# Routing-to-experts hand-over: warm-up matmul operand and count, item count moved ahead of the combine weights, earlier token copy, loop start taken from the register loaded at the top of the layer

A Trainium2 kernel in raw Bass, reviewed for correctness before it was run.

## The reference

~~~python
import jax
import jax.numpy as jnp
from jax import lax
import numpy as np
D_MODEL = 1024
BATCH = 1
SEQ = 256
DEPTH = 2
HEAD_DIM = 64
D_MIX = D_MODEL
A_WIDTH = D_MIX // 4
A_GROUPS = A_WIDTH // HEAD_DIM
CHUNK = 128
B_WIDTH = D_MIX // 2
B_HEADS = B_WIDTH // HEAD_DIM
DILATED_PATTERNS = ((128, 1), (512, 4), (2048, 16))
C_WIDTH = D_MIX - A_WIDTH - B_WIDTH
C_HEADS = C_WIDTH // HEAD_DIM
RET_CHUNK = 128
ROPE_BASE = 10000.0
IN_COLS = 2 * A_WIDTH + 3 * B_WIDTH + 4 * C_WIDTH
N_GROUPS = 4
EXPERTS_PER_GROUP = 4
N_EXPERTS = N_GROUPS * EXPERTS_PER_GROUP
TOP_K_INNER = 2
EXPERT_HIDDEN = D_MODEL // 2
EPS = 1e-6
kernel_name = 'hybrid_gmlp_dilated_retention_hmoe'
def rms_norm(x, g):
    xf = x.astype(jnp.float32)
    y = xf * lax.rsqrt(jnp.mean(xf * xf, axis=-1, keepdims=True) + EPS)
    return (y * g.astype(jnp.float32)).astype(x.dtype)
def causal_spatial_gating(z, ln_g, ln_b, w_s, b_s):
    bsz, seq, _ = z.shape
    u, v = jnp.split(z, 2, axis=-1)
    vf = v.astype(jnp.float32)
    mu = jnp.mean(vf, -1, keepdims=True)
    var = jnp.mean(jnp.square(vf - mu), -1, keepdims=True)
    vn = (vf - mu) * lax.rsqrt(var + EPS) * ln_g.astype(jnp.float32) + ln_b.astype(jnp.float32)
    vn = vn.reshape(bsz, seq // CHUNK, CHUNK, A_GROUPS, HEAD_DIM)
    causal = jnp.tril(jnp.ones((CHUNK, CHUNK), dtype=bool))
    w = jnp.where(causal, w_s.astype(jnp.float32), 0.0)
    s = jnp.einsum('gts,bcsgd->bctgd', w, vn) + b_s.astype(jnp.float32).T[:, :, None]
    return (u.astype(jnp.float32) * s.reshape(bsz, seq, A_WIDTH)).astype(z.dtype)
def dilated_branch(q, k, v, window, dilation):
    bsz, seq, nh, dh = q.shape
    back = window // dilation
    blk = back
    n_str = -(-seq // dilation)
    n_pad = -(-n_str // blk) * blk
    nb = n_pad // blk
    def to_streams(t):
        t = jnp.pad(t, ((0, 0), (0, n_str * dilation - seq), (0, 0), (0, 0)))
        t = t.reshape(bsz, n_str, dilation, nh, dh).transpose(0, 2, 1, 3, 4)
        t = jnp.pad(t, ((0, 0), (0, 0), (0, n_pad - n_str), (0, 0), (0, 0)))
        return t.reshape(bsz, dilation, nb, blk, nh, dh)
    def with_prev(t):
        prev = jnp.pad(t, ((0, 0), (0, 0), (1, 0), (0, 0), (0, 0), (0, 0)))[:, :, :-1]
        return jnp.concatenate([prev, t], axis=3)
    qs = to_streams(q)
    kb = with_prev(to_streams(k))
    vb = with_prev(to_streams(v))
    s = jnp.einsum('brnqhd,brnkhd->brnhqk', qs, kb,
                   preferred_element_type=jnp.float32) * (dh ** -0.5)
    qi = jnp.arange(blk)[:, None]
    ki = jnp.arange(2 * blk)[None, :]
    dist = blk + qi - ki
    band = (dist >= 0) & (dist <= back)
    first = (jnp.arange(nb) == 0)[:, None, None] & (ki < blk)[None]
    valid = band[None] & ~first
    s = jnp.where(valid[None, None, :, None], s, -jnp.inf)
    m = jnp.max(s, -1, keepdims=True)
    p = jnp.exp(s - m)
    l = jnp.sum(p, -1, keepdims=True)
    o = jnp.einsum('brnhqk,brnkhd->brnqhd', p / l, vb.astype(jnp.float32))
    lse = jnp.swapaxes((m + jnp.log(l))[..., 0], -1, -2)
    def from_streams(t):
        t = t.reshape((bsz, dilation, n_pad) + t.shape[4:])[:, :, :n_str]
        t = jnp.swapaxes(t, 1, 2)
        return t.reshape((bsz, n_str * dilation) + t.shape[3:])[:, :seq]
    return from_streams(o), from_streams(lse)
def dilated_attention(q, k, v):
    outs, lses = [], []
    for window, dilation in DILATED_PATTERNS:
        o, lse = dilated_branch(q, k, v, window, dilation)
        outs.append(o)
        lses.append(lse)
    wts = jax.nn.softmax(jnp.stack(lses, 0), axis=0)
    return jnp.einsum('pbsh,pbshd->bshd', wts, jnp.stack(outs, 0))
def rotary(x, pos):
    half = x.shape[-1] // 2
    inv = ROPE_BASE ** (-jnp.arange(half, dtype=jnp.float32) / half)
    ang = pos.astype(jnp.float32)[:, None] * inv[None]
    cos = jnp.cos(ang)[None, :, None, :]
    sin = jnp.sin(ang)[None, :, None, :]
    x1 = x[..., :half].astype(jnp.float32)
    x2 = x[..., half:].astype(jnp.float32)
    return jnp.concatenate([x1 * cos - x2 * sin, x1 * sin + x2 * cos], -1).astype(x.dtype)
def retention(q, k, v):
    bsz, seq, nh, dh = q.shape
    log_g = jnp.log(1.0 - 2.0 ** (-5.0 - jnp.arange(nh, dtype=jnp.float32)))
    c = RET_CHUNK
    nc = seq // c
    def chunks(t):
        return t.astype(jnp.float32).reshape(bsz, nc, c, nh, dh).transpose(1, 0, 3, 2, 4)
    qc, kc, vc = chunks(q), chunks(k * (dh ** -0.5)), chunks(v)
    idx = jnp.arange(c)
    diff = idx[:, None] - idx[None, :]
    decay_in = jnp.where(diff >= 0,
                         jnp.exp(log_g[:, None, None] * jnp.maximum(diff, 0)[None]), 0.0)
    k_decay = jnp.exp(log_g[:, None] * (c - 1 - idx)[None])[..., None]
    q_decay = jnp.exp(log_g[:, None] * (idx + 1)[None])[..., None]
    chunk_decay = jnp.exp(log_g * c)[:, None, None]
    def step(state, xs):
        qi, ki, vi = xs
        inner = jnp.einsum('bhqd,bhkd->bhqk', qi, ki) * decay_in
        o = (jnp.einsum('bhqk,bhkd->bhqd', inner, vi)
             + jnp.einsum('bhqd,bhde->bhqe', qi * q_decay, state))
        state = state * chunk_decay + jnp.einsum('bhkd,bhke->bhde', ki * k_decay, vi)
        return state, o
    state0 = jnp.zeros((bsz, nh, dh, dh), jnp.float32)
    _, o = lax.scan(step, state0, (qc, kc, vc))
    return o.transpose(1, 0, 3, 2, 4).reshape(bsz, seq, nh, dh)
def hier_moe(h, router_g, router_gb, router_e, router_eb, w_gate, w_up, w_down):
    bsz, seq, d = h.shape
    t = h.reshape(-1, d)
    n_tok = t.shape[0]
    g_logits = (t @ router_g).astype(jnp.float32) + router_gb.astype(jnp.float32)
    g_prob = jax.nn.softmax(g_logits, axis=-1)
    g_idx = jnp.argmax(g_logits, axis=-1)
    g_w = jnp.take_along_axis(g_prob, g_idx[:, None], axis=1)
    e_logits = ((t @ router_e).astype(jnp.float32) + router_eb.astype(jnp.float32)
                ).reshape(n_tok, N_GROUPS, EXPERTS_PER_GROUP)
    e_logits = jnp.take_along_axis(e_logits, g_idx[:, None, None], axis=1)[:, 0]
    top_v, top_i = lax.top_k(e_logits, TOP_K_INNER)
    top_w = jax.nn.softmax(top_v, axis=-1) * g_w
    expert_id = g_idx[:, None] * EXPERTS_PER_GROUP + top_i
    combine = jnp.sum(jax.nn.one_hot(expert_id, N_EXPERTS, dtype=jnp.float32)
                      * top_w[..., None], axis=1)
    y = jnp.zeros((n_tok, d), jnp.float32)
    for e in range(N_EXPERTS):
        he = jax.nn.silu(t @ w_gate[e]) * (t @ w_up[e])
        y = y + combine[:, e:e + 1] * (he @ w_down[e]).astype(jnp.float32)
    return y.astype(h.dtype).reshape(bsz, seq, d)
def hybrid_layer(x, norm1, w_in, a_ln_g, a_ln_b, a_ws, a_bs, ret_gn, w_out, norm2,
                 router_g, router_gb, router_e, router_eb, w_gate, w_up, w_down):
    bsz, seq, _ = x.shape
    h = rms_norm(x, norm1)
    z = h @ w_in
    sizes = [2 * A_WIDTH, B_WIDTH, B_WIDTH, B_WIDTH, C_WIDTH, C_WIDTH, C_WIDTH, C_WIDTH]
    za, bq, bk, bv, cq, ck, cv, cg = jnp.split(z, np.cumsum(sizes)[:-1].tolist(), axis=-1)
    def heads(t, n):
        return t.reshape(bsz, seq, n, HEAD_DIM)
    a_out = causal_spatial_gating(jax.nn.gelu(za), a_ln_g, a_ln_b, a_ws, a_bs)
    b_out = dilated_attention(heads(bq, B_HEADS), heads(bk, B_HEADS), heads(bv, B_HEADS))
    b_out = b_out.reshape(bsz, seq, B_WIDTH).astype(x.dtype)
    pos = jnp.arange(seq)
    ro = retention(rotary(heads(cq, C_HEADS), pos), rotary(heads(ck, C_HEADS), pos),
                   heads(cv, C_HEADS))
    mu = jnp.mean(ro, -1, keepdims=True)
    var = jnp.mean(jnp.square(ro - mu), -1, keepdims=True)
    on = ((ro - mu) * lax.rsqrt(var + EPS)).reshape(bsz, seq, C_WIDTH) * ret_gn.astype(jnp.float32)
    c_out = (jax.nn.silu(cg.astype(jnp.float32)) * on).astype(x.dtype)
    x = x + jnp.concatenate([a_out, b_out, c_out], axis=-1) @ w_out
    x = x + hier_moe(rms_norm(x, norm2), router_g, router_gb, router_e, router_eb,
                     w_gate, w_up, w_down)
    return x
def setup_inputs(seed: int = 0) -> dict:
    key = jax.random.key(seed)
    ks = jax.random.split(key, 20)
    L, D = DEPTH, D_MODEL
    def nrm(k, shape, scale):
        return scale * jax.random.normal(k, shape, jnp.float32)
    return {
        'x': nrm(ks[0], (BATCH, SEQ, D), 1.0),
        'norm1': 1.0 + nrm(ks[1], (L, D), 0.05),
        'w_in': nrm(ks[2], (L, D, IN_COLS), D ** -0.5),
        'a_ln_g': 1.0 + nrm(ks[3], (L, A_WIDTH), 0.05),
        'a_ln_b': nrm(ks[4], (L, A_WIDTH), 0.02),
        'a_ws': nrm(ks[5], (L, A_GROUPS, CHUNK, CHUNK), CHUNK ** -0.5),
        'a_bs': 1.0 + nrm(ks[6], (L, A_GROUPS, CHUNK), 0.1),
        'ret_gn': 1.0 + nrm(ks[7], (L, C_WIDTH), 0.05),
        'w_out': nrm(ks[8], (L, D_MIX, D), D_MIX ** -0.5),
        'norm2': 1.0 + nrm(ks[9], (L, D), 0.05),
        'router_g': nrm(ks[10], (L, D, N_GROUPS), D ** -0.5),
        'router_gb': nrm(ks[11], (L, N_GROUPS), 0.01),
        'router_e': nrm(ks[12], (L, D, N_EXPERTS), D ** -0.5),
        'router_eb': nrm(ks[13], (L, N_EXPERTS), 0.01),
        'w_gate': nrm(ks[14], (L, N_EXPERTS, D, EXPERT_HIDDEN), D ** -0.5),
        'w_up': nrm(ks[15], (L, N_EXPERTS, D, EXPERT_HIDDEN), D ** -0.5),
        'w_down': nrm(ks[16], (L, N_EXPERTS, EXPERT_HIDDEN, D), EXPERT_HIDDEN ** -0.5),
        'final_norm': 1.0 + nrm(ks[17], (D,), 0.05),
    }
def reference(x, norm1, w_in, a_ln_g, a_ln_b, a_ws, a_bs, ret_gn, w_out, norm2,
              router_g, router_gb, router_e, router_eb, w_gate, w_up, w_down, final_norm):
    for l in range(DEPTH):
        x = hybrid_layer(x, norm1[l], w_in[l], a_ln_g[l], a_ln_b[l], a_ws[l], a_bs[l],
                         ret_gn[l], w_out[l], norm2[l], router_g[l], router_gb[l],
                         router_e[l], router_eb[l], w_gate[l], w_up[l], w_down[l])
    return rms_norm(x, final_norm)
_drawn_inputs = setup_inputs
def setup_inputs(seed=0):
    import zlib
    import numpy as np
    out = dict(_drawn_inputs(seed))
    spreads = {}
    factors = {'a_ln_b': 4.402, 'router_gb': 2.902}
    for name, (base, spread) in spreads.items():
        noise = np.random.default_rng([zlib.crc32(name.encode()), seed]).standard_normal(out[name].shape)
        drawn = base * np.exp(spread * noise) if base else spread * noise
        out[name] = jnp.asarray(drawn.astype(out[name].dtype))
    for name, factor in factors.items():
        out[name] = (out[name] * factor).astype(out[name].dtype)
    return out
~~~

## The kernel before

This version passed the check below.

Parts that the change does not touch are left out, as marked.

~~~python
import numpy as np
import concourse.bass as bass
from concourse import mybir
from contextlib import ExitStack
F32 = mybir.dt.float32
F32R = mybir.dt.float32r
I32 = mybir.dt.int32
ALU = mybir.AluOpType
ACT = mybir.ActivationFunctionType
AX = mybir.AxisListType
P = 128
D = 1024
SEQ = 256
DEPTH = 2
T = SEQ // P
DC = D // P
HD = 64
COLS = 512
HID = D // 2
HC = HID // P
A_W, B_W, C_W = D // 4, D // 2, D // 4
GROUPS, PER_GROUP = 4, 4
EXPERTS = GROUPS * PER_GROUP
PAIRS = EXPERTS // 2
SLOTS = P // 2
ROUTE = GROUPS + EXPERTS
EPS = 1e-6
NEG = -1e30
ROOT_MAGIC = float(0x5f3759df)
CONST_PARTS = [("ident", P), ("ones", P), ("logc", 3 * P), ("decay", 4 * 2 * P), ("cos", SEQ), ("sin", SEQ), ("swap", P),
# ... lines 31 to 35 left out
CONST_COLS = _n
CONST_FIRST = 2 * P
def constant_table():
# ... lines 39 to 66 left out
    put("slot", np.tile(1 + np.arange(SLOTS), (P, 1)))
    put("prio", np.tile(EXPERTS - np.arange(EXPERTS), (P, 1)))
# ... lines 69 to 75 left out
def hybrid_trunk(nc, x_in, norm1, w_in, a_ln_g, a_ln_b, a_ws, a_bs, ret_gn, w_out, norm2, router_g, router_gb,
                 router_e, router_eb, w_gate, w_up, w_down, final_norm, table, out):
    ctx = ExitStack()
    with ctx:
        ctx.enter_context(nc.allow_non_contiguous_dma("small parameters"))
        def sb(name, shape, dt=F32):
            return ctx.enter_context(nc.sbuf_tensor(name, shape, dt))
        def signal(name, turn, start=0):
            return Signal(ctx.enter_context(nc.semaphore(name)), turn, start)
# ... lines 85 to 163 left out
        psum = ctx.enter_context(nc.psum_tensor("psum", [P, 8, 512], F32))
# ... lines 165 to 210 left out
        VSTEPS, VITEM, GSTEPS = 107, 3, 4
# ... lines 212 to 220 left out
        BQ, BK, ZA, CQK, CVG, BV = range(6)
        PIECE_BANK = (0, 2, 0, 2, 0, 0)
        PIECE_AFTER = {ZA: BQ + 1, CQK: BK + 1, CVG: ZA + 1, BV: CVG + 1}
        PIECE_COL = {BQ: 2 * A_W, BK: 2 * A_W + B_W, CQK: 2 * A_W + 3 * B_W, ZA: 0, BV: 2 * A_W + 2 * B_W,
                     CVG: 2 * A_W + 3 * B_W + 2 * C_W}
        SPLIT = {ZA: 0, CVG: 1, BV: 2, 6: 3, 7: 4}
        HI_BUFFER = {ZA: 0, CVG: 0, BV: 1, 6: 0, 7: 1}
        HI_AFTER = {CVG: ZA + 1, BV: CQK + 1, 6: CVG + 1, 7: BV + 1}
# ... lines 229 to 233 left out
        def _(sp):
            sp.dma_start(x[:], x_in.rearrange("b (t p) d -> p (b t) d", p=P)).then_inc(x_loaded.sem, 16)
            sp.wait_ge(range_zeroed.sem, 1)
            with sp.Fori(0, DEPTH) as l:
                first = sp.value_load(items[0:1, 1:2], min_val=0, max_val=4 * PAIRS * DEPTH)
                def load_piece(j, src):
                    s = j % 2
                    if j < 2:
                        sp.wait_ge(downed.sem, downed.at(first, 0))
                    else:
                        sp.wait_ge(projected.sem, projected.at(l, j - 1))
                    settle(sp)
                    sp.dma_start(piece[s], src).then_inc(piece_loaded[s].sem, 16)
                def load_halves(dst, src, loaded, used, g, q, back=0, halves=(0, 1), experts=(0, 1)):
                    for b in halves:
# ... lines 249 to 273 left out
                for n in range(2):
# ... lines 275 to 277 left out
                    load_halves(gate_w[1], gate_d, gate_loaded[1], None, None, l * PAIRS + 1, experts=(1 - n,))
                sp.wait_ge(items_ready.sem, items_ready.at(l, 1))
                settle(sp)
                last = sp.value_load(items[0:1, 1:2], min_val=PAIRS, max_val=4 * PAIRS * DEPTH)
# ... lines 282 to 308 left out
        def _(pool):
# ... lines 310 to 320 left out
            with pool.Fori(0, DEPTH) as l:
# ... lines 322 to 371 left out
                assert step[0] == GSTEPS, ("GSTEPS", step[0])
            pool.wait_ge(summed.sem, DEPTH + 1)
            pool.wait_ge(mix_params_loaded.sem, 16 * 4 * (DEPTH + 1))
            pool.wait_ge(gain1_loaded.sem, 16 * (DEPTH + 1))
            pool.wait_ge(ws_loaded.sem, 16 * (DEPTH + 1))
            pool.dma_start(za.rearrange("p t n -> p (t n)"),
                           final_norm.rearrange("(a n) -> a n", a=1).to_broadcast([P, D])).then_inc(final_loaded.sem, 16)
        @block.scalar
        def _(act):
# ... lines 381 to 387 left out
            with act.Fori(0, DEPTH) as l:
                def copy_turned(bank, count):
                    t, b = bank // 2, bank % 2
                    act.wait_ge(turned.sem, turned.at(l, count))
# ... lines 392 to 424 left out
                act.wait_ge(gelu_arg.sem, gelu_arg.at(l, 1))
                act.activation(work1[:], work0[:], ACT.Exp, scale=-2.0 * float(np.sqrt(2.0 / np.pi))).then_inc(gelu_exp.sem, 1)
                split_hi(CVG)
                copy_piece(CQK, qkc[:, 0:2, :].rearrange("p c t -> p (c t)"))
# ... lines 429 to 451 left out
                def copy_pick(n, o):
                    act.wait_ge(pick_turned.sem, pick_turned.at(n, 1))
                    act.activation(pickT[:, o].rearrange("p t n -> p (t n)"), psum[:, 6, 0:SEQ], ACT.Copy).then_inc(pickT_ready.sem, 1)
                act.wait_ge(items_ready.sem, items_ready.at(l, 1))
                settle(act)
                first = act.value_load(items[0:1, 0:1], min_val=0, max_val=4 * PAIRS * DEPTH)
                last = act.value_load(items[0:1, 1:2], min_val=PAIRS, max_val=4 * PAIRS * DEPTH)
                copy_pick(first + l, 0)
                def item(g, o):
                    act.wait_ge(gated.sem, gated.at(g, 2))
# ... lines 462 to 465 left out
                    for n in range(2):
                        act.wait_ge(downed.sem, downed.at(g, n + 1))
                        act.activation(y[:, n * COLS:(n + 1) * COLS], psum[:, 2 + n, :], ACT.Copy).then_inc(y_ready.sem, 1)
                with act.Fori(first, last, 2) as g0:
                    for o in range(2):
                        item(act.snap(g0 + o), o)
                act.wait_ge(x_added.sem, x_added.at(last, -1))
                square(0, work0)
        @block.tensor
        def _(pe):
            for used in (gated, upped, downed):
                for _ in range(used.start):
                    pe.nop().then_inc(used.sem, 1)
            ident = C("ident")
            pe.wait_ge(ident_loaded.sem, 16)
            pe.wait_ge(x_loaded.sem, 16)
            pe.wait_ge(range_zeroed.sem, 1)
            with pe.Fori(0, DEPTH) as l:
                prev = pe.value_load(items[0:1, 1:2], min_val=0, max_val=4 * PAIRS * DEPTH)
                def turn(src, t):
                    for b in range(2):
                        for c in range(4 * b, 4 * b + 4):
                            ins = pe.transpose(psum[:, 4 + 2 * t + b, (c % 4) * P:(c % 4 + 1) * P], src[:, t, c::DC], ident)
                        ins.then_inc(turned.sem, 1)
                def keep_warm(n, bank):
                    for _ in range(n):
                        pe.matmul(psum[:, bank, :], ident, C("decay")[:, 0:COLS], start=True, stop=True)
                def piece_arrived(j):
                    pe.wait_ge(piece_loaded[j % 2].sem, piece_loaded[j % 2].at(l, 16 * (j // 2 + 1)))
                def three_products(j, o, t, wait=False):
                    w = piece_hi[HI_BUFFER[j]], piece_lo[j % 2]
                    parts = ((0, 0), (1, 0), (0, 1))
                    for c in range(DC):
                        if wait and c % 4 == 0:
                            if j == 6:
                                pe.wait_ge(piece6_split.sem, piece6_split.at(l, c // 4 + 1))
                            else:
                                pe.wait_ge(piece_split.sem, piece_split.at(l, 2 * min(SPLIT[j], 3) + c // 4 + 1))
                        for n, (a, b) in enumerate(parts):
                            ins = pe.matmul(o, hT_parts[a][:, c, t * P:(t + 1) * P], w[b][:, c, :], start=(c == 0 and n == 0),
                                            stop=(c == DC - 1 and n == len(parts) - 1))
                    return ins
                def project(j, between=None):
                    w, bank = piece[j % 2], PIECE_BANK[j]
                    piece_arrived(j)
                    if j in PIECE_AFTER:
                        pe.wait_ge(proj_copied_a.sem, proj_copied_a.at(l, PIECE_AFTER[j]))
                        pe.wait_ge(proj_copied_d.sem, proj_copied_d.at(l, PIECE_AFTER[j]))
                    if j in (BQ, BK, CQK):
                        for m in range(4):
                            o = psum[:, bank + m // 2, (m % 2) * SEQ:(m % 2 + 1) * SEQ]
                            for c in range(DC):
                                if j == BQ and m == 0:
# ... lines 519 to 522 left out
                    else:
                        pe.wait_ge(hT_split.sem, hT_split.at(l, 1))
                        for t in range(T):
                            if t == 1 and between is not None:
                                between()
                            ins = three_products(j, psum[:, bank + t, :], t, wait=(t == 0))
                        ins.then_inc(projected.sem, 1)
                def score(k):
# ... lines 531 to 536 left out
                    for j in range(4):
                        q, kk = qkb[rows, j, :], qkb[rows, 4 + j, :]
                        pe.matmul(psum[:, 4, j * P:(j + 1) * P], q[:, 0:P], kk[:, 0:P], start=True, stop=True)
                        ins = pe.matmul(psum[:, 5 + j // 2, (j % 2) * SEQ:(j % 2 + 1) * SEQ], q[:, P:SEQ], kk,
                                        start=True, stop=True)
                    ins.then_inc(scored.sem, 1)
                def turn_probs(k):
                    pe.wait_ge(exped.sem, exped.at(l, k + 1))
                    for b in range(3):
                        for j in range(4):
                            ins = pe.transpose(psum[:, 4 + b, j * P:(j + 1) * P], scores[:, j, b * P:(b + 1) * P], ident)
                    ins.then_inc(probs_turned.sem, 1)
                def attend(k, bank):
                    pe.wait_ge(probs_copied_a.sem, probs_copied_a.at(l, k + 1))
                    pe.wait_ge(probs_copied_d.sem, probs_copied_d.at(l, k + 1))
                    for j in range(4):
                        cols = slice((2 * j + k) * HD, (2 * j + k + 1) * HD)
                        pe.matmul(psum[:, bank, j * HD:(j + 1) * HD], probsT[:, k, 0, j], vb[:, 0, cols], start=True, stop=True)
                        o = psum[:, bank, (4 + j) * HD:(5 + j) * HD]
                        pe.matmul(o, probsT[:, k, 1, j], vb[:, 0, cols], start=True, stop=False)
                        ins = pe.matmul(o, probsT[:, k, 2, j], vb[:, 1, cols], start=False, stop=True)
                    ins.then_inc(attended.sem, 1)
                def retain():
                    pe.wait_ge(decayed.sem, decayed.at(l, 1))
                    for j in range(4):
                        v = slice(j * HD, (j + 1) * HD)
                        pe.matmul(psum[:, 2, j * HD:(j + 1) * HD], scores[:, j, 0:P], vgc[:, 0, v], start=True, stop=True)
                        o = psum[:, 2, (4 + j) * HD:(5 + j) * HD]
                        pe.matmul(o, scores[:, j, P:2 * P], vgc[:, 0, v], start=True, stop=False)
                        ins = pe.matmul(o, scores[:, j, 2 * P:3 * P], vgc[:, 1, v], start=False, stop=True)
                    ins.then_inc(retained.sem, 1)
                for t in range(T):
                    pe.wait_ge(x_added.sem, x_added.at(prev, t - 1))
                    turn(x, t)
                pe.wait_ge(spread_ready.sem, spread_ready.at(l, 1))
                pe.matmul(psum[:, 3, 0:SEQ], C("ones"), spread, start=True, stop=True).then_inc(rstd_spread.sem, 1)
                project(BQ)
                pe.wait_ge(const_loaded.sem, 16)
                pe.wait_ge(ws_loaded.sem, ws_loaded.at(l, 16))
                for g in range(4):
                    ins = pe.transpose(psum[:, 7, g * P:(g + 1) * P], ws[:, g, :], ident)
                ins.then_inc(ws_turned.sem, 1)
                project(BK)
# ... lines 580 to 586 left out
                for n in range(2):
                    ins = pe.matmul(psum[:, 2 + n, :], C("swap"), qkc[:, 2 * n:2 * n + 2, :].rearrange("p c t -> p (c t)"),
                                    start=True, stop=True)
                ins.then_inc(swapped.sem, 1)
                project(CVG)
# ... lines 592 to 594 left out
                for c in range(2):
                    if c == 1:
                        pe.wait_ge(probs_copied_a.sem, probs_copied_a.at(l, 2))
                    for tile in range(2):
                        for j in range(2):
                            rows = slice(HD * j, HD * (j + 1))
                            q, kk = rot[rows, c, :], rot[rows, 2 + c, :]
                            bank = (2, 3, 6, 7)[2 * c + j]
                            ins = pe.matmul(psum[:, bank, 0:SEQ] if tile == 0 else psum[:, bank, SEQ:SEQ + P],
                                            kk[:, tile * P:(tile + 1) * P], q[:, tile * P:], start=True, stop=True)
                ins.then_inc(inner_ready.sem, 1)
                project(BV, retain)
                pe.wait_ge(vn_ready.sem, vn_ready.at(l, 1))
                for t in range(T):
                    for g in range(4):
                        ins = pe.matmul(psum[:, 3, t * A_W + g * HD:t * A_W + (g + 1) * HD], wsT[:, g, :],
                                        za[:, t, A_W + g * HD:A_W + (g + 1) * HD], start=True, stop=True)
                ins.then_inc(spatial_done.sem, 1)
                pe.wait_ge(proj_copied_a.sem, proj_copied_a.at(l, BV + 2))
                attend(0, 4)
                attend(1, 5)
                pe.wait_ge(attn_stored.sem, attn_stored.at(l, 2))
                for t in range(T):
                    turn(h, t)
                for n in range(2):
                    for t in range(T):
                        pe.wait_ge(turn_copied_d.sem, turn_copied_d.at(l, DC + 2 * t + 2))
                        three_products(6 + n, psum[:, 2 * t + n, :], t, wait=(t == 0)).then_inc(out_done.sem, 1)
                for t in range(T):
                    pe.wait_ge(x_mixed.sem, x_mixed.at(l, t + 1))
                    turn(x, t)
                pe.wait_ge(rw_scaled.sem, rw_scaled.at(l, 1))
                for t in range(T):
                    pe.wait_ge(turn_copied_a.sem, turn_copied_a.at(l, 2 + 2 * t))
                    for c in range(DC):
                        ins = pe.matmul(psum[:, 0, t * ROUTE:(t + 1) * ROUTE], hT[:, c, t * P:(t + 1) * P], rw[:, c, :],
                                        start=(c == 0), stop=(c == DC - 1))
                ins.then_inc(routed.sem, 1)
                keep_warm(5, 3)
                pe.wait_ge(assigned.sem, assigned.at(l, 1))
                asg = r["assign"]
                pe.matmul(psum[:, 1, 0:32], C("before"), asg[:].rearrange("p t e -> p (t e)"), start=True, stop=False)
                pe.matmul(psum[:, 1, 16:32], C("ones"), asg[:, 0, :], start=False, stop=True).then_inc(ranked.sem, 1)
                pe.matmul(psum[:, 2, 0:EXPERTS], C("ones"), asg[:, 0, :], start=True, stop=False)
                pe.matmul(psum[:, 2, 0:EXPERTS], C("ones"), asg[:, 1, :], start=False, stop=True).then_inc(ranked.sem, 1)
                pe.wait_ge(tokens_ready.sem, tokens_ready.at(l, 1))
                def gather(n, o, b):
                    for c in range(4 * b, 4 * b + 4):
                        for t in range(T):
                            ins = pe.matmul(psum[:, 4 + b, (c % 4) * P:(c % 4 + 1) * P], h[:, t, c::DC],
                                            pick[:, o, t].rearrange("p e s -> p (e s)"), start=(t == 0), stop=(t == T - 1))
                    ins.then_inc(gathered.sem, 1)
                def turn_pick(n, o):
                    pe.wait_ge(picked.sem, picked.at(n, 2))
                    for t in range(T):
                        ins = pe.transpose(psum[:, 6, t * P:(t + 1) * P], pickw[:, o, t].rearrange("p e s -> p (e s)"), ident)
                    ins.then_inc(pick_turned.sem, 1)
                def item(g, u, o):
                    for bank, w, loaded, turn_of, done in ((0, gate_w[o], gate_loaded[o], u, gated), (1, up_w, up_loaded, g, upped)):
                        for c in range(DC):
                            if c % 4 == 0:
                                if bank == 0:
                                    pe.wait_ge(xT_ready.sem, xT_ready.at(g + l, c // 4 + 1))
                                pe.wait_ge(loaded[c // 4].sem, loaded[c // 4].at(turn_of, loaded[0].turn))
                            for e in range(2):
                                ins = pe.matmul(psum[e * SLOTS:(e + 1) * SLOTS, bank, :], xT[:, o, c, e * SLOTS:(e + 1) * SLOTS],
                                                w[:, e, c, :], start=(c == 0), stop=(c == DC - 1))
                            if c % 4 == 3:
# ... lines 663 to 667 left out
                    for c in range(HC):
                        ins = pe.transpose(psum[:, 0, c * P:(c + 1) * P], he[:, c::HC], ident)
                    ins.then_inc(he_turned.sem, 1)
                    gather(n, 1 - o, 1)
                    pe.wait_ge(x_added.sem, x_added.at(g, 0))
                    turn_pick(n, 1 - o)
                    pe.wait_ge(heT_ready.sem, heT_ready.at(g, 1))
                    for n2 in range(2):
                        pe.wait_ge(down_loaded[n2].sem, down_loaded[n2].at(g, 32))
                        for c in range(HC):
                            for e in range(2):
                                ins = pe.matmul(psum[e * SLOTS:(e + 1) * SLOTS, 2 + n2, :], heT[:, c, e * SLOTS:(e + 1) * SLOTS],
                                                down_w[:, e, c, n2 * COLS:(n2 + 1) * COLS], start=(c == 0), stop=(c == HC - 1))
                        ins.then_inc(downed.sem, 1)
                    pe.wait_ge(pickT_ready.sem, pickT_ready.at(n, 1))
                    for n2 in range(2):
                        pe.wait_ge(y_ready.sem, y_ready.at(g, n2 + 1))
                        for t in range(T):
                            pe.wait_ge(x_added.sem, x_added.at(g, 2 * n2 + t - 1))
                            pe.matmul(psum[:, 6 + t, :], pickT[:, o, t, :], y[:, n2 * COLS:(n2 + 1) * COLS],
                                      start=True, stop=True).then_inc(scattered.sem, 1)
                pe.wait_ge(picked.sem, picked.at(prev + l, 1))
                gather(None, 0, 0)
                gather(None, 0, 1)
                turn_pick(prev + l, 0)
                pe.wait_ge(items_ready.sem, items_ready.at(l, 1))
                settle(pe)
                first = pe.value_load(items[0:1, 0:1], min_val=0, max_val=4 * PAIRS * DEPTH)
                last = pe.value_load(items[0:1, 1:2], min_val=PAIRS, max_val=4 * PAIRS * DEPTH)
                with pe.Fori(first, last, 2) as g0:
                    u = pe.snap(g0 >> 1)
                    item(g0, u, 0)
                    item(pe.snap(g0 + 1), u, 1)
        @block.vector
        def _(dve):
            V = nc.vector
            def inverse_roots(m, link):
                link(V.tensor_scalar(half_bits[:, 0:m], meansq[:, 0:m].bitcast(I32), 1, None, ALU.logical_shift_right))
                link(V.tensor_scalar(guess_bits[:, 0:m], half_bits[:, 0:m], -1.0, ROOT_MAGIC, ALU.mult, ALU.add))
                y0 = guess_bits[:, 0:m].bitcast(F32)
                for n in range(3):
                    link(V.scalar_tensor_tensor(newton[:, 0:m], y0, -0.5, meansq[:, 0:m], ALU.mult, ALU.mult))
                    link(V.tensor_tensor(newton[:, 0:m], newton[:, 0:m], y0, ALU.mult))
                    ins = V.scalar_tensor_tensor(rstd[:, 0:m], newton[:, 0:m], 1.5, y0, ALU.add, ALU.mult)
                    if n < 2:
                        link(ins)
                    y0 = rstd[:, 0:m]
                return ins
            V.memset(last_f[:], 0.0).then_inc(v_item.sem, 1)
            V.memset(items[:], 0).then_inc(range_zeroed.sem, 1)
            for k in range(x_added.start):
                V.memset(more[:, k:k + 1], 0.0).then_inc(x_added.sem, 1)
            def square():
                V.tensor_tensor_reduce(out=h[:, 1, :], in0=x[:, 1, :], in1=x[:, 1, :], scale=1.0, scalar=0.0,
# ... lines 722 to 726 left out
            with dve.Fori(0, DEPTH) as l:
# ... lines 728 to 732 left out
                def split_lo(j, b):
                    part = slice(None), slice(4 * b, 4 * b + 4)
                    dve.wait_ge(piece_hi_ready.sem, piece_hi_ready.at(l, 2 * SPLIT[j] + b + 1))
                    V.tensor_tensor(piece_lo[j % 2][part], piece[j % 2][part], piece_hi[HI_BUFFER[j]][part].bitcast(F32),
                                    ALU.subtract).then_inc(piece_split.sem, 1)
                def copy_piece(j, dst):
                    dve.wait_ge(projected.sem, projected.at(l, j + 1))
                    V.tensor_copy(dst, psum[:, PIECE_BANK[j] + 1, :]).then_inc(proj_copied_d.sem, 1)
                def mask(k):
# ... lines 742 to 747 left out
                    for b in range(2):
                        link(V.scalar_tensor_tensor(scores[:, 2 * b:2 * b + 2, P:3 * P],
                                                    psum[:, 5 + b, :].rearrange("p (j s) -> p j s", j=2), HD ** -0.5,
                                                    logc[:, P:3 * P].unsqueeze(1).to_broadcast([P, 2, SEQ]), ALU.mult, ALU.add))
                    link(V.tensor_reduce(nmax[:, k, 0:4], scores[:, :, 0:P], AX.X, ALU.max, negate=True))
                    V.tensor_reduce(nmax[:, k, 4:8], scores[:, :, P:3 * P], AX.X, ALU.max, negate=True).then_inc(masked.sem, 1)
                def copy_probs(k):
                    dve.wait_ge(probs_turned.sem, probs_turned.at(l, k + 1))
                    V.tensor_copy(probsT[:, k, 1].rearrange("p j t -> p (j t)"), psum[:, 5, :]).then_inc(probs_copied_d.sem, 1)
                def store_attention(k, bank):
                    link(V.reciprocal(rdenom[:, k, :], denom[:, k, :]))
                    dve.wait_ge(attended.sem, attended.at(l, k + 1))
                    dst = h[:, :, A_W:A_W + B_W].rearrange("p t (j e d) -> p t j e d", e=2, d=HD)[:, :, :, k, :]
                    V.tensor_tensor(dst, psum[:, bank, :].rearrange("p (t j d) -> p t j d", t=T, j=4),
                                    rdenom[:, k, :].rearrange("p (t j) -> p t j", t=T).unsqueeze(3).to_broadcast([P, T, 4, HD]),
                                    ALU.mult).then_inc(attn_stored.sem, 1)
                def pick_next(n, col, o, between=None):
                    def plink(k, ins):
                        ins.then_inc(v_pick.sem, 1)
                        dve.wait_ge(v_pick.sem, v_pick.at(n, k))
                    cols = slice(0, 2) if isinstance(col, int) else bass.ds(col, 2)
                    for t in range(T):
                        ins = V.tensor_tensor(pick[:, o, t], C("slot").unsqueeze(1).to_broadcast([P, 2, SLOTS]),
                                              r["rank"][:, t, cols].unsqueeze(2).to_broadcast([P, 2, SLOTS]), ALU.is_equal)
                        if t == 0:
                            plink(1, ins)
# ... lines 774 to 777 left out
                    for t in range(T):
                        ins = V.tensor_tensor(pickw[:, o, t], pick[:, o, t],
                                              r["cw"][:, t, cols].unsqueeze(2).to_broadcast([P, 2, SLOTS]), ALU.mult)
                        if t == 0:
                            plink(2, ins)
                    ins.then_inc(picked.sem, 1)
                    rk = r["rank"][:, :, cols]
                    plink(3, V.tensor_scalar(rk, rk, -float(SLOTS), None, ALU.add))
                def copy_tokens(n, o):
                    for b in range(2):
                        dve.wait_ge(gathered.sem, gathered.at(n, b + 1))
# ... lines 789 to 855 left out
                for j, bank in ((0, 2), (2, 6)):
                    link(V.tensor_tensor(scores[:, j:j + 2, 0:SEQ], psum[:, bank:bank + 2, 0:SEQ], dec[:, j:j + 2, :], ALU.mult))
                    ins = V.tensor_tensor(scores[:, j:j + 2, SEQ:SEQ + P], psum[:, bank:bank + 2, SEQ:SEQ + P],
                                          dec[:, j:j + 2, 0:P], ALU.mult)
                    if j == 0:
# ... lines 861 to 868 left out
                sq = work1[:, 512:1024].rearrange("p (k d) -> p k d", d=HD)
                link(V.tensor_reduce(gsum[:], o, AX.X, ALU.add))
                link(V.tensor_scalar(gsum[:], gsum[:], 1.0 / HD, None, ALU.mult))
                link(V.tensor_tensor(cen, o, gsum[:].unsqueeze(2).to_broadcast([P, 8, HD]), ALU.subtract))
                link(V.tensor_tensor(sq, cen, cen, ALU.mult))
                link(V.tensor_reduce(gsum[:], sq, AX.X, ALU.add))
                link(V.tensor_scalar(meansq[:], gsum[:], 1.0 / HD, EPS, ALU.mult, ALU.add))
                link(inverse_roots(8, link))
# ... lines 877 to 893 left out
                for n in range(2):
                    for t in range(T):
                        dve.wait_ge(out_done.sem, out_done.at(l, n * T + t + 1))
                        xs = x[:, t, n * COLS:(n + 1) * COLS]
                        ins = V.tensor_tensor(xs, psum[:, 2 * t + n, :], xs, ALU.add)
                        if n == 0:
# ... lines 900 to 907 left out
                R = {k: t[:] for k, t in r.items()}
# ... lines 909 to 913 left out
                gl = r["logit"][:, :, 0:GROUPS]
                link(V.tensor_reduce(R["gmax"], gl, AX.X, ALU.max))
                V.tensor_tensor(R["gsh"], gl, r["gmax"][:].to_broadcast([P, T, 4]), ALU.subtract)
                both(lambda t: V.scalar_tensor_tensor(r["geq"][:, t, :], r["logit"][:, t, 0:GROUPS], r["gmax"][:, t, :],
                                                      C("prio")[:, 0:GROUPS], ALU.is_equal, ALU.mult))
                link(V.tensor_reduce(R["gp"], R["geq"], AX.X, ALU.max))
                link(V.tensor_tensor(R["goh"], R["geq"], r["gp"][:].to_broadcast([P, T, 4]), ALU.is_equal))
                link(V.tensor_scalar(R["gpen"], R["goh"], -NEG, NEG, ALU.mult, ALU.add))
# ... lines 922 to 924 left out
                for m, eq, pr, oh, sel in (("m1", "eq1", "p1", "oh1", "sel"), ("m2", "eq2", "p2", "oh2", "sel2")):
                    if sel == "sel2":
                        link(V.scalar_tensor_tensor(R["sel2"], R["oh1"], 3 * NEG, R["sel"], ALU.mult, ALU.add))
                    link(V.tensor_reduce(R[m], R[sel], AX.X, ALU.max))
                    both(lambda t: V.scalar_tensor_tensor(r[eq][:, t, :], r[sel][:, t, :], r[m][:, t, :], C("prio"),
                                                          ALU.is_equal, ALU.mult))
                    link(V.tensor_reduce(R[pr], R[eq], AX.X, ALU.max))
                    link(V.tensor_tensor(R[oh], R[eq], r[pr][:].to_broadcast([P, T, EXPERTS]), ALU.is_equal))
                V.tensor_tensor(R["assign"], R["oh1"], R["oh2"], ALU.add).then_inc(assigned.sem, 1)
                V.tensor_tensor(R["d"], R["m2"], R["m1"], ALU.subtract).then_inc(route_args.sem, 1)
                dve.wait_ge(assigned.sem, assigned.at(l, 1))
                dve.wait_ge(ranked.sem, ranked.at(l, 1))
                link(V.scalar_tensor_tensor(R["rank"], psum[:, 1, 0:32].rearrange("p (t e) -> p t e", t=T), 1.0, R["assign"],
                                            ALU.add, ALU.mult))
                def combine_weights():
                    dve.wait_ge(route_exps.sem, route_exps.at(l, 1))
                    V.tensor_scalar(R["e1"], R["e"], 1.0, None, ALU.add)
                    link(V.tensor_reduce(R["gsum"], R["gexp"], AX.X, ALU.add))
                    V.reciprocal(R["gw"], R["gsum"])
                    link(V.reciprocal(R["w1"], R["e1"]))
                    link(V.tensor_tensor(R["w1"], R["w1"], R["gw"], ALU.mult))
                    V.tensor_tensor(R["cw"], R["oh1"], r["w1"][:].to_broadcast([P, T, EXPERTS]), ALU.mult)
                    link(V.tensor_tensor(R["w2"], R["w1"], R["e"], ALU.mult))
                    link(V.tensor_tensor(R["t1"], R["oh2"], r["w2"][:].to_broadcast([P, T, EXPERTS]), ALU.mult))
                    link(V.tensor_tensor(R["cw"], R["cw"], R["t1"], ALU.add))
                pick_next(prev + l, 0, 0, combine_weights)
                dve.wait_ge(ranked.sem, ranked.at(l, 2))
                link(V.tensor_reduce(fullest[:], psum[:, 2, 0:EXPERTS], AX.X, ALU.max))
                V.tensor_copy(items[:, 0:1], last_f[:])
                for k in range(3):
                    ins = V.tensor_scalar(more[:, k:k + 1], fullest[:], SLOTS * (k + 1) + 0.5, float(PAIRS), ALU.is_gt, ALU.mult)
                link(ins)
                link(V.tensor_reduce(more_sum[:], more[:], AX.X, ALU.add))
                link(V.scalar_tensor_tensor(last_f[:], last_f[:], float(PAIRS), more_sum[:], ALU.add, ALU.add))
                V.tensor_copy(items[:, 1:2], last_f[:]).then_inc(items_ready.sem, 1)
                assert step[0] == VSTEPS, ("VSTEPS", step[0])
                dve.wait_ge(items_ready.sem, items_ready.at(l, 1))
                settle(dve)
                first = dve.value_load(items[0:1, 0:1], min_val=0, max_val=4 * PAIRS * DEPTH)
                last = dve.value_load(items[0:1, 1:2], min_val=PAIRS, max_val=4 * PAIRS * DEPTH)
                copy_tokens(first + l, 0)
                def item(g, o):
                    istep = [0]
                    def ilink(ins):
                        istep[0] += 1
                        ins.then_inc(v_item.sem, 1)
                        dve.wait_ge(v_item.sem, v_item.at(g, istep[0] + 1))
                    pick_next(g + l + 1, dve.snap(((g + 1) & (PAIRS - 1)) * 2), 1 - o)
                    dve.wait_ge(gate_exp.sem, gate_exp.at(g, 1))
                    ilink(V.tensor_scalar(sig, sig, 1.0, None, ALU.add))
                    ilink(V.reciprocal(sig, sig))
                    ilink(V.tensor_tensor(sig, sig, psum[:, 0, :], ALU.mult))
                    dve.wait_ge(upped.sem, upped.at(g, 2))
                    V.tensor_tensor(he, sig, psum[:, 1, :], ALU.mult).then_inc(he_ready.sem, 1)
                    copy_tokens(g + l + 1, 1 - o)
                    for n in range(2):
                        for t in range(T):
                            k = 2 * n + t
                            dve.wait_ge(scattered.sem, scattered.at(g, k + 1))
                            xs = x[:, t, n * COLS:(n + 1) * COLS]
                            V.tensor_tensor(xs, psum[:, 6 + t, :], xs, ALU.add).then_inc(x_added.sem, 1)
                    dve.wait_ge(x_added.sem, x_added.at(g, 4))
                    assert istep[0] == VITEM, ("VITEM", istep[0])
                with dve.Fori(first, last, 2) as g0:
                    for o in range(2):
                        item(dve.snap(g0 + o), o)
                square()
            step = [0]
            def link(ins):
                step[0] += 1
                ins.then_inc(v_last.sem, 1)
                dve.wait_ge(v_last.sem, step[0])
            dve.wait_ge(squared.sem, squared.at(DEPTH, 1))
            dve.wait_ge(summed.sem, summed.at(DEPTH, 1))
            link(V.tensor_scalar(meansq[:, 0:T], sumsq[:], 1.0 / D, EPS, ALU.mult, ALU.add))
            link(inverse_roots(T, link))
            dve.wait_ge(final_loaded.sem, 16)
            for t in range(T):
                V.scalar_tensor_tensor(h[:, t, :], x[:, t, :], rstd[:, t:t + 1], za.rearrange("p t n -> p (t n)"),
                                       ALU.mult, ALU.mult).then_inc(out_ready.sem, 1)
NAMES = ["x", "norm1", "w_in", "a_ln_g", "a_ln_b", "a_ws", "a_bs", "ret_gn", "w_out", "norm2", "router_g", "router_gb",
         "router_e", "router_eb", "w_gate", "w_up", "w_down", "final_norm"]
def kernel(**inputs):
    import concourse.bacc as bacc
    from concourse.bass_utils import run_bass_kernel_spmd as run
    nc = bacc.Bacc("TRN2", target_bir_lowering=False, num_devices=1)
    arrays, args = {}, []
    for name in NAMES:
        a = np.ascontiguousarray(inputs[name])
        arrays[f"in_{name}"] = a
        args.append(nc.dram_tensor(f"in_{name}", a.shape, mybir.dt.from_np(a.dtype), kind="ExternalInput").ap())
    arrays["table"] = constant_table()
    args.append(nc.dram_tensor("table", (P, CONST_COLS), F32, kind="ExternalInput").ap())
    args.append(nc.dram_tensor("out", (1, SEQ, D), F32, kind="ExternalOutput").ap())
# ... lines 1019 to 1021 left out
~~~

## The change

The change shortens the stretch between routing and the first expert item. The vector engine now publishes the item range right after the first pick, before the combine weights, and copies the first gathered tokens before it loads the new loop bound. TensorE loads that bound before the pick transpose, and both engines start their item loops from `prev`, which saves one register load each. The filler matmuls that keep the PE clock up drop from five to two and stream a weight piece already in SBUF instead of the decay table.

~~~diff
--- before.py
+++ after.py
@@ -488,9 +488,9 @@
                             ins = pe.transpose(psum[:, 4 + 2 * t + b, (c % 4) * P:(c % 4 + 1) * P], src[:, t, c::DC], ident)
                         ins.then_inc(turned.sem, 1)
                 def keep_warm(n, bank):
                     for _ in range(n):
-                        pe.matmul(psum[:, bank, :], ident, C("decay")[:, 0:COLS], start=True, stop=True)
+                        pe.matmul(psum[:, bank, :], ident, piece[0][:, 0, :], start=True, stop=True)
                 def piece_arrived(j):
                     pe.wait_ge(piece_loaded[j % 2].sem, piece_loaded[j % 2].at(l, 16 * (j // 2 + 1)))
                 def three_products(j, o, t, wait=False):
                     w = piece_hi[HI_BUFFER[j]], piece_lo[j % 2]
@@ -629,9 +629,9 @@
                     for c in range(DC):
                         ins = pe.matmul(psum[:, 0, t * ROUTE:(t + 1) * ROUTE], hT[:, c, t * P:(t + 1) * P], rw[:, c, :],
                                         start=(c == 0), stop=(c == DC - 1))
                 ins.then_inc(routed.sem, 1)
-                keep_warm(5, 3)
+                keep_warm(2, 3)
                 pe.wait_ge(assigned.sem, assigned.at(l, 1))
                 asg = r["assign"]
                 pe.matmul(psum[:, 1, 0:32], C("before"), asg[:].rearrange("p t e -> p (t e)"), start=True, stop=False)
                 pe.matmul(psum[:, 1, 16:32], C("ones"), asg[:, 0, :], start=False, stop=True).then_inc(ranked.sem, 1)
@@ -688,14 +688,13 @@
                                       start=True, stop=True).then_inc(scattered.sem, 1)
                 pe.wait_ge(picked.sem, picked.at(prev + l, 1))
                 gather(None, 0, 0)
                 gather(None, 0, 1)
-                turn_pick(prev + l, 0)
                 pe.wait_ge(items_ready.sem, items_ready.at(l, 1))
                 settle(pe)
-                first = pe.value_load(items[0:1, 0:1], min_val=0, max_val=4 * PAIRS * DEPTH)
                 last = pe.value_load(items[0:1, 1:2], min_val=PAIRS, max_val=4 * PAIRS * DEPTH)
-                with pe.Fori(first, last, 2) as g0:
+                turn_pick(prev + l, 0)
+                with pe.Fori(prev, last, 2) as g0:
                     u = pe.snap(g0 >> 1)
                     item(g0, u, 0)
                     item(pe.snap(g0 + 1), u, 1)
         @block.vector
@@ -946,24 +945,27 @@
                     V.tensor_tensor(R["cw"], R["oh1"], r["w1"][:].to_broadcast([P, T, EXPERTS]), ALU.mult)
                     link(V.tensor_tensor(R["w2"], R["w1"], R["e"], ALU.mult))
                     link(V.tensor_tensor(R["t1"], R["oh2"], r["w2"][:].to_broadcast([P, T, EXPERTS]), ALU.mult))
                     link(V.tensor_tensor(R["cw"], R["cw"], R["t1"], ALU.add))
-                pick_next(prev + l, 0, 0, combine_weights)
-                dve.wait_ge(ranked.sem, ranked.at(l, 2))
-                link(V.tensor_reduce(fullest[:], psum[:, 2, 0:EXPERTS], AX.X, ALU.max))
-                V.tensor_copy(items[:, 0:1], last_f[:])
-                for k in range(3):
-                    ins = V.tensor_scalar(more[:, k:k + 1], fullest[:], SLOTS * (k + 1) + 0.5, float(PAIRS), ALU.is_gt, ALU.mult)
-                link(ins)
-                link(V.tensor_reduce(more_sum[:], more[:], AX.X, ALU.add))
-                link(V.scalar_tensor_tensor(last_f[:], last_f[:], float(PAIRS), more_sum[:], ALU.add, ALU.add))
-                V.tensor_copy(items[:, 1:2], last_f[:]).then_inc(items_ready.sem, 1)
+                def count_items():
+                    dve.wait_ge(ranked.sem, ranked.at(l, 2))
+                    link(V.tensor_reduce(fullest[:], psum[:, 2, 0:EXPERTS], AX.X, ALU.max))
+                    V.tensor_copy(items[:, 0:1], last_f[:])
+                    for k in range(3):
+                        ins = V.tensor_scalar(more[:, k:k + 1], fullest[:], SLOTS * (k + 1) + 0.5, float(PAIRS), ALU.is_gt, ALU.mult)
+                    link(ins)
+                    link(V.tensor_reduce(more_sum[:], more[:], AX.X, ALU.add))
+                    link(V.scalar_tensor_tensor(last_f[:], last_f[:], float(PAIRS), more_sum[:], ALU.add, ALU.add))
+                    V.tensor_copy(items[:, 1:2], last_f[:]).then_inc(items_ready.sem, 1)
+                def after_pick():
+                    count_items()
+                    combine_weights()
+                pick_next(prev + l, 0, 0, after_pick)
                 assert step[0] == VSTEPS, ("VSTEPS", step[0])
+                copy_tokens(prev + l, 0)
                 dve.wait_ge(items_ready.sem, items_ready.at(l, 1))
                 settle(dve)
-                first = dve.value_load(items[0:1, 0:1], min_val=0, max_val=4 * PAIRS * DEPTH)
                 last = dve.value_load(items[0:1, 1:2], min_val=PAIRS, max_val=4 * PAIRS * DEPTH)
-                copy_tokens(first + l, 0)
                 def item(g, o):
                     istep = [0]
                     def ilink(ins):
                         istep[0] += 1
@@ -984,9 +986,9 @@
                             xs = x[:, t, n * COLS:(n + 1) * COLS]
                             V.tensor_tensor(xs, psum[:, 6 + t, :], xs, ALU.add).then_inc(x_added.sem, 1)
                     dve.wait_ge(x_added.sem, x_added.at(g, 4))
                     assert istep[0] == VITEM, ("VITEM", istep[0])
-                with dve.Fori(first, last, 2) as g0:
+                with dve.Fori(prev, last, 2) as g0:
                     for o in range(2):
                         item(dve.snap(g0 + o), o)
                 square()
             step = [0]
~~~

## The check

The check is the build for the chip, then a run in the instruction-level simulator with its race detector on. The run must end, and the outputs must be finite and agree with the reference within bounds. The ways it can end:

A. it passes
B. a data race: two accesses to the same memory (SBUF, PSUM or DRAM) that nothing orders, a PSUM bank conflict among them
C. a semaphore race: a wait that different increments can meet, or an increment or clear that is not ordered with a wait and can change what the wait sees
D. deadlock or hang: instructions wait on each other for ever, whether the build finds the cycle, the simulator stops, or the run times out
E. NaN or inf turns up in an output or on the way
F. wrong values: finite, but they differ from the reference by more than the check allows
G. a read of memory that was never written or still holds another tile's data, or an access out of bounds
H. the build refuses the kernel: no space, an operand or instruction that the hardware rules do not allow, or a check of the builder such as low-precision accumulation
I. the chip stops the program with an error

## The review, before the run

**1. `keep_warm` and the life of `piece[0]` (least trusted).** The moving operand changes from `C("decay")[:, 0:COLS]`, a constant, to `piece[0][:, 0, :]`, a buffer that DMA rewrites.

- The earlier write is ordered. Piece 6 is the last one in `piece[0]`. `three_products(6, ...)` waits on `piece6_split`, which should follow the load through the hi and lo splits.
- For the next write, SBUF size matters. Each `gate_w[o]` is 2·8·512·4 B = 32 KiB per partition. `up_w` and `down_w` are also 32 KiB each, so the expert weights take 128 KiB.
- `piece`, `piece_hi` and `piece_lo` are two 16 KiB buffers each, 96 KiB in all. The sum is 224 KiB before `x`, `h`, `hT`, the constants and the attention scratch. The Trainium skill's SBUF page gives 224 KiB active and about 208 KiB usable.
- `load_piece` agrees. For `j < 2` it waits for `downed.at(first, 0)`, meaning every down product of the previous layer. A private piece buffer would not need that wait.
- Before its `items_ready` wait, SP already loads `gate_w[1]` for the second pair, in expert halves (`experts=(1 - n,)`), as piece storage becomes free. The first item's up and down weights are needed sooner, so they are probably issued there too. Piece 6 itself is dead once split, since its matmuls read only `piece_hi` and `piece_lo`.
- `keep_warm(2, 3)` runs after `routed`, well after `out_done`. PE has not yet waited on any expert `loaded` semaphore, and no visible SP wait covers this new reader. An expert-weight DMA into those bytes and the PE read are then unordered. The product is discarded, so values survive, but a race detector sees a read against a write.
- No expert-weight DMA races with the read if `piece[0]` is private, or if its overlay is first loaded after `items_ready`. That signal follows `ranked`, which PE issues after `keep_warm`. The allocation lines and most of SP's loads are not shown.
- Dtype and shape look fine: both operands appear to be F32 and the moving operand is [128, 512]. Bank 3 is free because PE has waited for both `x_mixed` counts.

**2. `count_items` moved into `pick_next`.** It waits for `ranked.at(l, 2)`, which PE issues before any pick wait, so there is no cycle. It still has four links, so `VSTEPS` stays 107. Bank 2 is next written by the down products. PE reaches those after `items_ready`, hence after the linked `fullest` read. `last_f` is copied to `items[:, 0:1]` before its linked update.

**3. Earlier `items_ready`.** It no longer implies `route_exps`. `combine_weights` keeps its own wait, and `pickw` follows the final linked `cw` add. ACT's exponentials precede its `items_ready` wait. Old `items` values are read at the top of the layer, far before the new write.

**4. `copy_tokens(prev + l, 0)` before the `items_ready` wait.** That signal comes from the vector engine itself, so no cross-engine edge is lost. Each half waits for `gathered`. PE issues both gathers after `picked` 1 and before its own `items_ready` wait, so there is no deadlock.

**5. `turn_pick` after the bound load.** It waits for `picked` 2, which does not depend on PE reaching the item loop. ACT's `copy_pick` waits for `pick_turned`. Bank 6 was evacuated before routing.

**6. `Fori(prev, last, 2)`.** `prev` is `items[1]` at the top of the layer: 0 in layer 0, then the previous `last`. The new `items[0]` receives the same value. The 0 to 64 bounds on PE are unchanged.

**7. Counts.** `picked` is still 2 per turn and `v_pick` 3. `items_ready`, `gathered` and `pick_turned` keep one producer each and the same totals.

**8. Numerics.** No arithmetic that reaches the output changed.

Chances: A 31%, B 60%, C 2%, D 2%, E 1%, F 1%, G 1%, H 2%, I 0%.
Forecast: B.

## The result

The version failed with a data race.

~~~text
RaceCondition: Single-core race (core 0)
READ(down_w) without proper synchronization with prior op WRITE(down_w) that updates down_loaded0 to 16, but this READ only waited on down_loaded0 >= 0. The prior op is SDMA packets on HWDGE queue of SP (qSPDynamicHW) engines 0,1,2,3,4,5,6,7,8,9,10,11,12,13,14,15 (#15 on engine 0).
Prior Instruction I-190 :  SP DMACopy out=[dt.float32@down_w_set:[[8192, 128], [1024, 4], [1, 512]], R64[SP_bcreg0_lo:SP_bcreg0_hi]] in=[dt.float32@in_w_down_set:R[SP_tmp_129][[1024, 512], [1, 1], [1, 512]], R64[SP_bcreg0_lo:SP_bcreg0_hi]] queue=qSPDynamicHW mode=Copy oob_is_err=True cce_op=AluOpType.bypass single_packet=False ant_dge_precooked=False  update:S[down_loaded0]+=16
Current Instruction I-1665 :  PE Matmult out=[dt.float32@psum_set+1536:[[4096, 128], [1, 512]]] in=[dt.float32@down_w_set:[[8192, 128], [1, 512]], dt.float32@const_set:[[2640, 128], [1, 128]]] start_tensor_calc=True stop_tensor_calc=True tile_size=(128, 128) tile_position=(0, 0) 
~~~

## The repair

A later version passed the same check. Against the failing version:

~~~diff
--- before.py
+++ after.py
@@ -624,19 +624,18 @@
                     pe.wait_ge(x_mixed.sem, x_mixed.at(l, t + 1))
                     turn(x, t)
                 pe.wait_ge(rw_scaled.sem, rw_scaled.at(l, 1))
                 for t in range(T):
                     pe.wait_ge(turn_copied_a.sem, turn_copied_a.at(l, 2 + 2 * t))
                     for c in range(DC):
                         ins = pe.matmul(psum[:, 0, t * ROUTE:(t + 1) * ROUTE], hT[:, c, t * P:(t + 1) * P], rw[:, c, :],
                                         start=(c == 0), stop=(c == DC - 1))
                 ins.then_inc(routed.sem, 1)
-                keep_warm(2, 3)
                 pe.wait_ge(assigned.sem, assigned.at(l, 1))
                 asg = r["assign"]
                 pe.matmul(psum[:, 1, 0:32], C("before"), asg[:].rearrange("p t e -> p (t e)"), start=True, stop=False)
                 pe.matmul(psum[:, 1, 16:32], C("ones"), asg[:, 0, :], start=False, stop=True).then_inc(ranked.sem, 1)
                 pe.matmul(psum[:, 2, 0:EXPERTS], C("ones"), asg[:, 0, :], start=True, stop=False)
                 pe.matmul(psum[:, 2, 0:EXPERTS], C("ones"), asg[:, 1, :], start=False, stop=True).then_inc(ranked.sem, 1)
                 pe.wait_ge(tokens_ready.sem, tokens_ready.at(l, 1))
                 def gather(n, o, b):
                     for c in range(4 * b, 4 * b + 4):
~~~

## Why

The message names one PE read and one SP write.

**The read.** It is a Matmult with output `psum_set+1536`. `psum` is `[P, 8, 512]`, so 1536 = 3·512 is bank 3. One operand is 128 columns at the start of `const_set`. The other is 512 contiguous elements at the start of `down_w_set`, and both start and stop are true. Of the printed PE code, only `keep_warm(2, 3)` has this form, through the changed line `pe.matmul(psum[:, bank, :], ident, piece[0][:, 0, :], start=True, stop=True)`. So `piece[0]` is a view of the storage of `down_w`, beginning at its first byte.

**The write.** It is an SP DMA to `down_w_set` with pattern `[[8192, 128], [1024, 4], [1, 512]]`. The row is 8192 = 2 experts · 4 chunks · 1024 columns. The pattern covers the first 512 columns of the four chunks of one expert, from offset zero. Its first run is exactly the 512 elements that `piece[0][:, 0, :]` names.

**The missing order.** The write raises `down_loaded0` to 16, and PE "only waited on down_loaded0 >= 0", which means it had not waited at all. The one printed PE wait on that semaphore is `pe.wait_ge(down_loaded[n2].sem, down_loaded[n2].at(g, 32))`. It stands inside `item`, after `keep_warm` in code order. `last` is loaded with `min_val=PAIRS`, so by the second layer PE would already have passed such waits. The message therefore belongs to the first layer, before any item.

`items_ready` does not order the pair either. The vector engine publishes it after `ranked`, which PE raises on matmuls that come after `keep_warm`. A load that waited for `items_ready` would have come after the read. The checker saw the load first, so SP issues this load without that wait, as a prefetch into piece storage that is no longer needed. The old readers of `piece[0]` were finished by then. The new filler is a later reader that neither SP's prefetch nor any PE wait takes into account. The earlier operand, `C("decay")[:, 0:COLS]`, lay in the constant table and had no such neighbour.

**The repair.** The only changed line deletes `keep_warm(2, 3)`. With it go both filler matmuls and their reads of `down_w`. This cures the race, because the unordered access no longer exists. It loses the filler work and whatever that did for the PE clock (not measured); no printed line uses the product.

The repair leaves the helper's definition as it was. It also leaves the moved `count_items`, the earlier `copy_tokens(prev + l, 0)`, the later `turn_pick` and the loops from `prev`. All of these were in the version that passed, so none of them brings the failure about without the filler's read. Lowering the filler count from five to two is also unrelated, since a single such matmul would make the same read.

Putting `C("decay")` back as the operand would remove the same read and keep the filler (not run with the other changes).

The evidence does not show the allocation line that makes the overlay, the SP line that issued the load, or what that line waits for. It also does not show whether the left-out lines hold other calls of `keep_warm`. If they do, they did not race in the repaired run.

## On a chip

On a chip the matmul could read a mix of old and new weight bytes, but the printed code shows no harm to the output. Nothing printed reads the filler's product in bank 3, and the first down product there is issued with `start=(c == 0)`, which by the Trainium skill's page "PSUM — Partial Sum Buffer" overwrites instead of adding. This rests on that page and the printed code, not on a chip run.

## The review in hindsight

The forecast and the place were right. The deciding step was the storage sum. The expert weights came to 128 KiB and the piece buffers to 96 KiB, so the pieces could not all be private. The tool names `down_w`.

The supporting clue was also sound: `load_piece` for `j < 2` waits on `downed`, a wait that a private buffer would not need. The review then asked what could order the new read. It found that PE "has not yet waited on any expert `loaded` semaphore", which the message states for one of them as `down_loaded0 >= 0`. It also noted that `items_ready` follows `ranked`, which PE issues after `keep_warm`, so a load issued after that signal would come after the read.

It called the early down load probable rather than certain. That was as far as the printed lines went, and the run settled it. The review's clearance of the reordered vector work, the loop starts and the counts agrees with the repaired version, which keeps all of them and passes.

## What to carry to other kernels

When a filler or warm-up instruction gets a new operand, treat it as a real reader: find what else shares the operand's storage and who writes there next, even though the product is thrown away. Add up the SBUF sizes. If the named buffers exceed the partition, some are overlays, and a buffer whose last reader is done may already be receiving a prefetch. A constant that is loaded once, with storage that nothing else shares, has no later writer to race with; check still that the filler waits for its load and that its output bank is free.
